# A change to a kernel

A Trainium2 kernel in raw Bass. Each change is traced through the code before it is run; then its result is given, and at the end why.

## The inputs

From the reference program:

~~~python
D_MODEL = 1024
BATCH = 1
SEQ = 256
DEPTH = 1
GRID_W = 64
CTX_LEN = 256
M_HEADS = 8
M_QK_DIM = 64
M_V_DIM = 128
M_QK = M_HEADS * M_QK_DIM
M_V = M_HEADS * M_V_DIM
M_CHUNK = 64
H_HEADS = 8
H_K_DIM = 128
H_V_DIM = 128
H_K = H_HEADS * H_K_DIM
H_V = H_HEADS * H_V_DIM
H_CHUNK = 16
FFN_HIDDEN = 2816
N_MOD = 9
EPS = 1e-6
PROJ_SIZES = (M_QK, M_QK, M_V, M_V, 2 * M_HEADS, 2 * M_HEADS,
              H_K, 2 * H_K, H_V, H_V, D_MODEL, D_MODEL)
DEPTH_2 = 2
D_FF = 2816
NSA_HEADS = 8
NSA_GROUPS = 2
NSA_HPG = NSA_HEADS // NSA_GROUPS
NSA_DH = 64
CMP_BLOCK = 32
CMP_STRIDE = 16
CMP_HIDDEN = 256
SEL_BLOCK = 64
SEL_TOPN = 16
WINDOW = 512
Q_BLOCK = 64
GLA_HEADS = 4
GLA_DK = 128
GLA_DV = 256
GLA_RANK = 16
GLA_TAU = 16.0
GLA_CHUNK = 64
REL_BUCKETS = 32
REL_MAX_DIST = 1024
NEG = -1e30
D_IN = sum(W_IN_SPLITS)
_drawn_inputs = setup_inputs
def setup_inputs(seed=0):
    out = dict(first_inputs(seed))
    for name, value in second_inputs(seed + 1).items():
        if name != "x":
            out[name + "_2"] = value
    return out
def setup_inputs(seed=0):
    import zlib
    import numpy as np
    out = dict(_drawn_inputs(seed))
    spreads = {}
    factors = {'mlstm_norm': 4.247,
     'hgrn_lb_logits': 5.844,
     'hgrn_norm': 2.743,
     'cmp_pos_k_2': 4.309,
     'gla_a_b_2': 2.905,
     'ffn2_norm': 3.015}
    for name, (base, spread) in spreads.items():
        noise = np.random.default_rng([zlib.crc32(name.encode()), seed]).standard_normal(out[name].shape)
        drawn = base * np.exp(spread * noise) if base else spread * noise
        out[name] = jnp.asarray(drawn.astype(out[name].dtype))
    for name, factor in factors.items():
        out[name] = (out[name] * factor).astype(out[name].dtype)
    return out
~~~

## The kernel

This version passes the check below. Parts that the changes do not touch are left out, as marked.

~~~python
import math
import numpy as np
import concourse.bass as bass
from concourse import mybir
from contextlib import ExitStack
F32 = mybir.dt.float32
F32R = mybir.dt.float32r
I32 = mybir.dt.int32
ALU = mybir.AluOpType
ACT = mybir.ActivationFunctionType
AX = mybir.AxisListType
P = 128
D = 1024
KD = D // P
S = 256
ST = S // P
F = 2816
FT = F // P
N = 512
CW = 4
# ... lines 21 to 27 stand in the diff
        def sb(name, shape, dt=F32):
            return ctx.enter_context(nc.sbuf_tensor(name, shape, dt))
        def sem(name):
            return ctx.enter_context(nc.semaphore(name))
        ring = sb("ring", [P, SLOTS, CW, N])
        xT = sb("xT", [P, KD, 2 * S])
        ARENA = 26 * 1024
# ... lines 35 to 37 left out
        def parts(name, at, *shape):
            return nc.alloc_sbuf_tensor_at(name, [P, *shape], F32R, offset=at)
        ring_r = parts("ring_parts", FIRST, SLOTS, CW, N)
        xT_r = parts("xT_parts", AT_XT, KD, 2 * S)
        X = sb("X", [P, 2 * ST, D])
# ... lines 43 to 51 stand in the diff
        ss = sb("ss", [P, 2, 4])
        var = sb("var", [P, 4])
        sd = sb("sd", [P, 4])
        spare = sb("spare", [P, 1])
# ... lines 56 to 62 stand in the diff
            v = arena[0:parts, at:at + size]
            if len(shape) == 2:
                return v.rearrange("p (a b) -> p a b", b=shape[1])
            if len(shape) == 3:
# ... lines 67 to 73 stand in the diff
        xTl_r = parts("xT_low_parts", AT_ARENA + 4 * 13312, KD, 2 * S)
        high = parts("ring_high", AT_ARENA + 4 * 17408, SLOTS, CW * N)
        AT_XN = AT_ARENA + 4 * ARENA + 4 * 2 * ST * D
# ... lines 77 to 82 left out
        both = room(4096, 2, 2, S)
        sil2 = room(5120, 2, S)
        def x_low(nt, k, t_, parts=False):
# ... lines 86 to 88 left out
        H = 8
        wg = room(ARENA - KD * P, KD, P)
# ... lines 91 to 107 left out
        lf = room(15376, 4, 2 * S)
# ... lines 109 to 120 left out
        bF = sb("bF", [P, 33])
# ... lines 122 to 125 left out
        lbl = sb("lbl", [P, 2, 2, H])
# ... lines 127 to 131 left out
        gains2 = sb("gains2", [P, 6, KD])
# ... lines 133 to 162 left out
        pair = [ctx.enter_context(nc.psum_tensor(f"pair{i}", [P, 2, N], F32)) for i in range(4)]
        bank = [pair[i // 2][:, i % 2, :] for i in range(8)]
        acc, trb, misc = bank[0:4], bank[4:6], bank[6:8]
        loaded = [sem(f"chunk_loaded{i}") for i in range(SLOTS)]
        read = [sem(f"chunk_read{i}") for i in range(SLOTS)]
# ... lines 168 to 183 left out
        consts = sem("consts_loaded")
        more_consts = sem("more_consts_loaded")
        acc_full = sem("acc_full")
        evac = [sem(f"evacuated{i}") for i in range(4)]
# ... lines 188 to 193 stand in the diff
        resid = sem("residual_updated")
        squares = sem("squares_of_half_summed")
        var_done = sem("first_half_squares_kept")
# ... lines 197 to 255 left out
        NCH = t["stream"].shape[0]
        block = ctx.enter_context(nc.Block())
        class Count:
            def __init__(self):
                self.block = 0
# ... lines 261 to 271 stand in the diff
            order = []
            for f in range(FT):
                order.append(("up", f))
# ... lines 275 to 279 left out
        def up(v, i, per):
            return v if i is None else v + i * per
        @block.sync
# ... lines 283 to 290 stand in the diff
            for n in range(turns * SLOTS, NCH):
                sp.wait_ge(read[n % SLOTS], n // SLOTS)
                sp.dma_start(ring[:, n % SLOTS], t["stream"][n]).then_inc(loaded[n % SLOTS], 16)
        @block.tensor
        def _(pe):
            c = Count()
            owed = []
            def mm(o, l, r, start, stop, inc=None):
                m = pe.matmul(o, l, r, start=start, stop=stop)
                if inc is not None:
                    m.then_inc(inc, 1)
                elif owed:
                    m.then_inc(owed.pop(), 1)
            def chunk_wait(n, i=None, per=0):
                pe.wait_ge(loaded[n % SLOTS], up(16 * (n // SLOTS + 1), i, 16 * per))
            def bank_wait(n, i=None, per=0):
                if n >= 4:
                    pe.wait_ge(evac[n % 4], up(n // 4, i, per))
# ... lines 309 to 314 left out
            def group_tile(n, ch, first, last, lhs, width, rows=P, i=None, cper=0, nper=0):
                bank_wait(n, i, nper)
                for k in range(KD):
                    if first and k % CW == 0:
                        chunk_wait(ch + k // CW, i, cper)
                    inc = None
                    if k == KD - 1:
                        inc = acc_full
                    elif last and k == CW - 1:
                        inc = read[ch % SLOTS]
                    mm(acc[n % 4][0:rows, 0:width], lhs(k), ring[:, (ch + k // CW) % SLOTS, k % CW, 0:width],
# ... lines 326 to 373 stand in the diff
                        if h == 0:
                            pe.wait_ge(rstd_done, c.rstd + t_ + 1)
                        for j in range(4):
# ... lines 377 to 379 left out
                            if owed and j == 0:
                                m.then_inc(owed.pop(), 1)
# ... lines 382 to 388 left out
            def ffn(nt):
                block_chunk.append(c.chunk)
                T = nt * P
                settled()
                def weights(j, i, width):
                    slot = (c.chunk + j) % SLOTS
                    at = slice(i * width, (i + 1) * width)
                    return ring_r[:, slot].rearrange("p a b -> p (a b)")[:, at], high[:, slot, at]
                def up_tile(j, f):
# ... lines 398 to 400 left out
                    for q in range(4):
                        part, half = divmod(q, 2) if f == 0 else divmod(q, 2)[::-1]
                        if f == 0 and half == 0:
                            pe.wait_ge(x_split, c.split - (0 if part else nt))
                        o = pair[f % 2][:, half, :]
                        for k in range(4 * part, 4 * part + 4):
                            wl, wh = weights(j, 2 * k + half, P)
                            last = half == 1 and k == KD - 1
                            inc = (up4_full if nt == 4 else up_full) if last else None
# ... lines 410 to 421 left out
                def down_tile(j, i):
# ... lines 423 to 428 left out
                    for f, t_, n in passes:
                        gh, gl = (gh4[:, f % 2, :], gl4[:, f % 2, :]) if nt == 4 else (gh2[:, f % 4, :], gl2[:, f % 4, :])
                        if nt == 4 and f == 0 and n == 1 and t_ == 0:
                            pe.wait_ge(prod4_done, c.f + FT)
                        wl, wh = weights(j, 2 * (f % 2) + n, N)
                        ts_ = slice(t_ * P, (t_ + 1) * P)
                        inc = None
                        if f == FT - 1:
                            inc = dn_full
                        elif n == 1 and t_ == nt - 1:
                            inc = g4_read if nt == 4 else g_read
                        mm3(down_bank(nt, t_, n), gh[:, ts_], gl[:, ts_], wl, wh, f == 0, f == FT - 1, inc)
# ... lines 441 to 446 stand in the diff
                c.block += 1
            def down(nt, kt, src):
                for n in range(2):
                    for k in range(kt):
                        q = n * kt + k
                        ch = c.chunk + q // CW
                        if q % CW == 0:
                            chunk_wait(ch)
                        for t_ in range(nt):
                            if k == 0:
                                bank_wait(c.acc + t_)
                            inc = None
                            if k == kt - 1:
                                inc = acc_full
                            elif q % CW == CW - 1 and t_ == nt - 1:
                                inc = read[ch % SLOTS]
                            mm(acc[(c.acc + t_) % 4][:, :], src[:, k, t_ * P:(t_ + 1) * P],
                               ring[:, ch % SLOTS, q % CW, :], k == 0, k == kt - 1, inc)
                            if k == kt - 1 and q % CW == CW - 1 and t_ == nt - 1:
                                owed.append(read[ch % SLOTS])
# ... lines 467 to 473 stand in the diff
                    for n, t_ in enumerate(tiles):
                        group_tile(c.acc, c.chunk, n == 0, n == len(tiles) - 1,
                                   lambda k: src[:, k, t_ * P:(t_ + 1) * P], width)
# ... lines 477 to 484 left out
            def dense_features(lo, hi, jobs=(0, 1, 2, 3), rows=P):
                for m, j in enumerate(jobs):
                    bank_wait(c.acc)
                    last = m == len(jobs) - 1
                    for k in range(KD):
                        if m == 0 and k % CW == 0:
                            chunk_wait(c.chunk + k // CW)
                        inc = acc_full if k == KD - 1 else read[c.chunk % SLOTS] if last and k == CW - 1 else None
# ... lines 493 to 496 left out
                owed.append(read[(c.chunk + 1) % SLOTS])
                c.chunk += 2
# ... lines 499 to 505 stand in the diff
                        m.then_inc(tr_full, 1)
                        c.tr += 1
                pe.wait_ge(tr_out, c.tr)
# ... lines 509 to 682 left out
                def turn(h):
                    pe.wait_ge(ns_w, c.ns + h + 1)
                    if c.ns + h:
                        pe.wait_ge(ns_pa, c.ns + h)
                        pe.wait_ge(ns_pb, c.ns + h)
                    L = Lb[:, h % 2, :]
                    for kind in range(2):
                        for u in range(3):
                            o = kind * 384 + u * P
                            pe.transpose(trb[kind][:, u * P:(u + 1) * P], L[:, o:o + P], ident[:, :])
                    for tt in range(2):
                        m = pe.transpose(trb[tt][0:15, 384:N], L[:, 768 + 16 * tt:783 + 16 * tt], ident[:, :])
                    m.then_inc(ns_t, 1)
# ... lines 696 to 720 left out
            def layer():
# ... lines 722 to 753 left out
                pe.wait_ge(attn_done, c.at)
# ... lines 755 to 789 left out
        def _(act):
            c = Count()
            def step(ins):
                c.seq += 1
                ins.then_inc(act_seq, 1)
# ... lines 795 to 824 stand in the diff
                        act.wait_ge(resid, c.resid - 2 * nt + q + 1)
                    elif source == "products":
                        m = c.acc - 4 + q
                        act.wait_ge(evac[m % 4], m // 4 + 1)
# ... lines 829 to 833 left out
                    if n:
                        c.sd += 1
                        act.wait_ge(var_done, c.sd)
                        act.wait_ge(squares, c.squares)
                        act.activation(sd[:, t_:t_ + 1], ss[:, 1, t_:t_ + 1], ACT.Sqrt,
# ... lines 839 to 844 stand in the diff
                    act.wait_ge(x_turned, c.turned)
                    a, b = a_of(t_), b_of(t_)
# ... lines 847 to 852 left out
            def split(b, j):
                ch = block_chunk[b] + j
                act.wait_ge(loaded[ch % SLOTS], 16 * (ch // SLOTS + 1))
                act.activation(high[:, ch % SLOTS, :],
                               ring[:, ch % SLOTS].rearrange("p a b -> p (a b)"), ACT.Copy).then_inc(high_ready, 1)
            def ffn(nt, then_ffn=False):
                def hidden_high(f):
# ... lines 860 to 862 left out
                    act.activation(gh4[:, f % 2, :], gT[:, f, :], ACT.Copy).then_inc(gh4_done, 1)
                def gate_wide(f):
# ... lines 865 to 867 left out
                    act.activation(sil4[:, f % 2, :], pair[f % 2][:, 0, :], ACT.Silu).then_inc(sil4_done, 1)
                def cross_copy(f):
                    act.wait_ge(up_full, c.f + f + 1)
                    if f >= 2:
                        act.wait_ge(both_done, c.f + f - 1)
                    act.activation(cross[:, f % 2, :, :], pair[f % 2][:, :, S:2 * S], ACT.Copy).then_inc(cross_done, 1)
                def gate(f):
                    act.wait_ge(both_done, c.f + f + 1)
                    if f >= 2:
                        act.wait_ge(g_done, c.f + f - 1)
                    act.activation(sil2[:, f % 2, :], both[:, f % 2, 0, :], ACT.Silu).then_inc(sil_done, 1)
                def ahead(j):
                    if j + 3 < BLOCK:
                        split(c.block, j + 3)
                    elif then_ffn and j + 3 < BLOCK + 2:
                        split(c.block + 1, j + 3 - BLOCK)
                split(c.block, 2)
                for j, (what, i) in enumerate(ffn_order(nt)):
# ... lines 886 to 891 stand in the diff
                            sqrt_table()
                    elif nt == 4:
                        if 2 * i + 2 < FT:
                            hidden_high(2 * i + 2)
# ... lines 896 to 909 stand in the diff
                if nt == 2:
                    c.f += FT
                c.block += 1
                c.resid += 2 * nt
            def mlstm():
# ... lines 915 to 918 left out
                for j in range(4):
                    act.wait_ge(acc_full, c.acc + 1)
                    act.activation(km[:, j, :], acc[c.acc % 4][:, :], ACT.Identity,
                                   bias=bF[:, 4 + j:5 + j]).then_inc(evac[c.acc % 4], 1)
# ... lines 923 to 928 left out
                act.activation(lfr[:, 0:S], lfr[:, 0:S], ACT.Exp, scale=-1.0).then_inc(em_done, 1)
# ... lines 930 to 948 left out
            def lower_bounds():
                act.wait_ge(lb_step, 1)
                act.activation(lbl[:, :, :, :], lbl[:, :, :, :], ACT.Exp).then_inc(lb_step, 1)
# ... lines 952 to 1064 left out
            def layer(l):
# ... lines 1066 to 1076 left out
                for x in range(2):
                    act.wait_ge(acc_full, c.acc + 1)
                    act.activation(hid[:, x, :, 0:30],
                                   acc[c.acc % 4][:, 0:64].rearrange("p (a b) -> p a b", b=32)[:, :, 0:30],
                                   ACT.Silu).then_inc(evac[c.acc % 4], 1)
# ... lines 1082 to 1084 left out
                for g in range(2):
                    for t_ in range(2):
                        act.wait_ge(acc_full, c.acc + 1)
                        act.activation(gm2[:, t_, g * N:(g + 1) * N], acc[c.acc % 4][:, :],
                                       ACT.Sigmoid).then_inc(evac[c.acc % 4], 1)
# ... lines 1090 to 1093 left out
                for j in range(4):
                    act.wait_ge(acc_full, c.acc + 1)
                    act.activation(kh[:, j, 0:S], acc[c.acc % 4][:, 0:S], ACT.Copy).then_inc(evac[c.acc % 4], 1)
# ... lines 1097 to 1101 left out
                def take(dst, n, func=ACT.Copy):
                    act.wait_ge(acc_full, c.acc + 1)
                    g, t_ = divmod(n, 2)
                    act.activation(dst[:, t_, g * N:(g + 1) * N], acc[c.acc % 4][:, :],
                                   func).then_inc(evac[c.acc % 4], 1)
# ... lines 1107 to 1118 left out
                split(c.block, 0)
                split(c.block, 1)
                norm(2, "products", lambda t_: gains2[:, 3 * l + 2, :], lambda t_: None, 2)
# ... lines 1122 to 1132 stand in the diff
            hgrn()
            norm(2, "residual", lambda t_: normA[:, 4, :], lambda t_: modT[:, 32:40, 0], 2)
            ffn(2, True)
# ... lines 1136 to 1141 left out
        def _(dve):
            c = Count()
            def step(ins):
# ... lines 1145 to 1186 stand in the diff
                    dve.tensor_scalar(var[:, t_:t_ + 1], ss[:, 0, t_:t_ + 1], EPS, None,
                                      ALU.add).then_inc(var_done, 1)
                c.squares += 2 * nt
                for t_ in range(nt):
                    c.sd += 1
# ... lines 1192 to 1201 stand in the diff
                    dve.wait_ge(x_whole, c.turned + q + 1)
                    high_, whole = xT_r[:, ks, t_ * P:(t_ + 1) * P], x_low(split, ks, t_)
                    step(dve.tensor_copy(high_, whole))
                    dve.tensor_tensor(out=x_low(split, ks, t_, True), in0=whole, in1=high_,
                                      op=ALU.subtract).then_inc(x_split, 1)
                c.turned += 2 * nt
            def low(b, j):
                slot = (block_chunk[b] + j) % SLOTS
                dve.wait_ge(high_ready, b * BLOCK + j + 1)
                w = ring[:, slot].rearrange("p a b -> p (a b)")
                dve.tensor_tensor(out=ring_r[:, slot].rearrange("p a b -> p (a b)"), in0=w, in1=high[:, slot, :],
                                  op=ALU.subtract).then_inc(low_ready, 1)
            def ffn(nt, update, then_ffn=False):
# ... lines 1215 to 1218 left out
                def ahead(j):
                    if j + 3 < BLOCK:
                        low(c.block, j + 3)
                    elif then_ffn and j + 3 < BLOCK + 2:
                        low(c.block + 1, j + 3 - BLOCK)
# ... lines 1224 to 1231 left out
                def both_sum(f):
                    dve.wait_ge(cross_done, c.f + f + 1)
                    dve.tensor_tensor(out=both[:, f % 2, :, :], in0=pair[f % 2][:, :, 0:S], in1=cross[:, f % 2, :, :],
                                      op=ALU.add).then_inc(both_done, 1)
                def product(f):
                    dve.wait_ge(sil_done, c.f + f + 1)
                    fstep(dve.tensor_tensor(out=gf[:, f % 2, :], in0=sil2[:, f % 2, :], in1=both[:, f % 2, 1, :],
                                            op=ALU.mult))
                    if f >= 4:
                        dve.wait_ge(g_read, c.dn + f - 3)
                    fstep(dve.tensor_copy(gh2[:, f % 4, :], gf[:, f % 2, :]))
                    dve.tensor_tensor(out=gl2[:, f % 4, :], in0=gf[:, f % 2, :], in1=gh2[:, f % 4, :],
                                      op=ALU.subtract).then_inc(g_done, 1)
                low(c.block, 2)
                for j, (what, i) in enumerate(ffn_order(nt)):
# ... lines 1247 to 1252 stand in the diff
                    elif nt == 4:
                        if 2 * i + 2 < FT:
                            hidden_low(2 * i + 2)
# ... lines 1256 to 1265 stand in the diff
                        ahead(j)
                    else:
                        ahead(j)
# ... lines 1269 to 1277 left out
            def gated(slot_of):
                def update(t_, n, src, out_of):
# ... lines 1280 to 1285 left out
                    else:
                        ins.then_inc(evac[out_of % 4], 1)
                        dve.wait_ge(evac[out_of % 4], out_of // 4 + 1)
# ... lines 1289 to 1291 left out
            def evacuate(dst, fn):
                dve.wait_ge(acc_full, c.acc + 1)
                fn(dst, acc[c.acc % 4]).then_inc(evac[c.acc % 4], 1)
                c.acc += 1
            def mlstm():
# ... lines 1297 to 1308 left out
                dve.wait_ge(acc_full, c.acc + 1)
                b = acc[c.acc % 4]
                dve.tensor_scalar(igr, b[0:40, :], bF[0:40, 32:33], None, ALU.add)
                dve.tensor_scalar(zr, b[64:104, :], bF[64:104, 32:33], None,
                                  ALU.add).then_inc(evac[c.acc % 4], 1)
# ... lines 1314 to 1426 left out
            def lower_bounds():
                m = den[:, :, :].rearrange("p a b -> p (a b)")
                dve.tensor_scalar(nbF[:, :], bF[:, :], -1.0, None, ALU.mult)
                step(dve.tensor_tensor(out=lb[:, :, :], in0=lbl[:, :, 0, :], in1=lbl[:, :, 1, :], op=ALU.max))
                dve.tensor_tensor(out=lbl[:, :, :, :].rearrange("p a b c -> p b a c")[:, 0], in0=lbl[:, :, 0, :],
                                  in1=lb[:, :, :], op=ALU.subtract)
                dve.tensor_tensor(out=lbl[:, :, 1, :], in0=lbl[:, :, 1, :], in1=lb[:, :, :],
                                  op=ALU.subtract).then_inc(lb_step, 1)
                dve.wait_ge(lb_step, 2)
                step(dve.tensor_tensor(out=omlb[:, :, :], in0=lbl[:, :, 0, :], in1=lbl[:, :, 1, :], op=ALU.add))
                step(dve.reciprocal(omlb[:, :, :], omlb[:, :, :]))
                step(dve.tensor_tensor(out=lb[:, :, :], in0=lbl[:, :, 0, :], in1=omlb[:, :, :], op=ALU.mult))
                dve.tensor_scalar(omlb[:, :, :], lb[:, :, :], -1.0, 1.0, ALU.mult, ALU.add).then_inc(lb_step, 1)
# ... lines 1440 to 1461 left out
                def collect(l):
                    pair = (trb, misc)[l % 2]
                    c.a += 1
                    dve.wait_ge(lv_a, c.a)
                    if c.p:
                        dve.wait_ge(lv_p, c.p)
                    c.p += 1
                    if LEVELS[l] == P:
                        o = Pl[:, :, 0, P:S] if d == 0 else Pl[:, :, 1, 0:P]
                        dve.tensor_copy(o, pair[0][:, :].rearrange("p (h b) -> p h b", b=P)).then_inc(lv_p, 1)
                    else:
                        for st in range(2):
                            ins = dve.copy_predicated(Pl[:, :, st, st * P:(st + 1) * P],
                                                mask[:, l - 1, :].unsqueeze(1).to_broadcast([P, 4, P]),
                                                pair[st][:, :].rearrange("p (h b) -> p h b", b=P))
                        ins.then_inc(lv_p, 1)
# ... lines 1478 to 1630 left out
            def layer(l):
# ... lines 1632 to 1682 left out
                dve.wait_ge(evac[n % 4], n // 4 + 1)
# ... lines 1684 to 1695 left out
                dve.wait_ge(evac[n % 4], n // 4 + 1)
# ... lines 1697 to 1708 left out
                for g in range(2):
                    for t_ in range(2):
                        part = scratch[:, (2 * g + t_) * N:(2 * g + t_ + 1) * N]
                        cols = slice(g * N, (g + 1) * N)
                        gate = gm2[:, t_, D + g * N:D + (g + 1) * N]
                        evacuate(part, lambda o, b: dve.tensor_tensor(out=o, in0=b[:, :], in1=gate, op=ALU.mult))
                        n = c.acc - 1
                        dve.wait_ge(evac[n % 4], n // 4 + 1)
# ... lines 1717 to 1722 left out
            def block_norm(dst, gain, done):
                for t_ in rstds(2):
                    pass
                for n in range(2):
                    for t_ in range(2):
                        cols = slice(n * N, (n + 1) * N)
# ... lines 1729 to 1739 stand in the diff
            dve.wait_ge(ones_set, 1)
            mlstm()
# ... lines 1742 to 1754 left out
        def _(gp):
# ... lines 1756 to 1766 left out
            gp.dma_start(gateB[:, 1, :], t["fgain"][0:1].to_broadcast([P, D])).then_inc(final_in, 16)
# ... lines 1768 to 1772 left out
            gp.dma_start(TB, bass.AP(t["scratch"].tensor, P - 1, [[H * RW - 1, P], [RW, H], [1, S]])).then_inc(
# ... lines 1774 to 1776 left out
            for n in range(2):
                for t_ in range(2):
                    cols = slice(n * N, (n + 1) * N)
# ... lines 1780 to 1787 stand in the diff
def level_masks():
    p = np.arange(P)
    out = np.zeros((2, P, 7, P), np.float32)
# ... lines 1791 to 1807 left out
def kernel(**inputs):
# ... lines 1809 to 1812 left out
    tiles = []
    def add(w, col_lists):
        for g in groups_of(w, col_lists):
            tiles.extend(g[:, k] for k in range(g.shape[1]))
    halves = [r(0, N), r(N, 2 * N)]
    def add_ffn(w_in, w_out, nt):
        up = [np.concatenate([w_in[:, f * P:(f + 1) * P], w_in[:, F + f * P:F + (f + 1) * P]], 1)
# ... lines 1820 to 1823 left out
        if nt == 2:
            order = []
            for f in range(FT):
                order.append((up, f))
                if f % 2 == 0 and 2 <= f <= FT - 4:
                    order.append((down, f // 2 - 1))
# ... lines 1830 to 1836 stand in the diff
        [0, 512, 512, D, D, 16, 16, D, 2 * D, D, D, D])
    add(w, [Q0 + r(N), K0 + r(N), V0 + r(N), V0 + N + r(N), O0 + r(N), O0 + N + r(N), GM0 + r(N), GM0 + N + r(N)])
# ... lines 1839 to 1867 left out
    wg = np.zeros((D, P), np.float32)
    bg = np.zeros(P, np.float32)
    for n, at in enumerate((I0, I0 + 8, F0, F0 + 8)):
        wg[:, 32 * n:32 * n + 8] = w[:, at:at + 8]
        bg[32 * n:32 * n + 8] = b[at:at + 8]
    bF = np.concatenate([b[Q0:V0], b[HQ0:HI0], bg]).reshape(33, P).T
    bT = np.concatenate([b[V0:I0], b[GM0:GH0], b[GH0:], b[HI0:GM0]])[None]
    stream = np.stack(tiles).reshape(-1, CW, P, N).transpose(0, 2, 1, 3)
    def feat(a):
        return np.moveaxis(a.reshape(*a.shape[:-1], KD, P), -1, 0)
    arrays = {
# ... lines 1879 to 1886 stand in the diff
        "mgain": v["mlstm_norm"],
        "hgain": v["hgrn_norm"],
# ... lines 1889 to 1912 left out
~~~

## The check

Each version is built for the chip and then run in the instruction-level simulator with its race detector on. The run must end, and the outputs must be finite and agree with the reference within bounds. A version can fail by a data race, a semaphore race, a deadlock, NaN or inf, wrong values, a read of memory that it has not written, or a refusal by the build. The simulator fills memory that was never written with NaN and refuses most reads of bytes that still belong to an earlier tile.

## Change 1, to the kernel above

~~~diff
--- before.py
+++ after.py
@@ -21,7 +21,8 @@
 FIRST = 16512
 SLOTS = 4
 EPS = 1e-6
-MODS = (0, 1, 3, 4, 6, 7, 2, 5, 8)
+MODS = ((0, 1), (3, 4), (6, 7), (2, 5), (8,))
+MOD_TILES = 14
 def build(nc, t, out):
     ctx = ExitStack()
     with ctx:
@@ -43,9 +44,8 @@
         xn = sb("xn", [P, 2, D])
         ident = sb("ident", [P, P])
         cT = sb("cT", [P, KD, 2])
-        scT = sb("scT", [P, KD, 2])
         gains = sb("gains", [P, 3, KD])
-        pick = sb("pick", [2, 2, P])
+        pick = sb("pick", [P, 2, P])
         modT = sb("modT", [P, 48, 2])
         normA = sb("normA", [P, 5, KD])
         gateB = sb("gateB", [P, 4, D])
@@ -56,7 +56,7 @@
         rstd = sb("rstd", [P, 4])
         diag = sb("diag", [P, 4, P])
         tmp = sb("tmp", [P, 2, N])
-        modrow = sb("modrow", [2, 2, N])
+        modrow = sb("modrow", [P, 2, N])
         def room(at, *shape, parts=P):
             size = int(np.prod(shape))
             assert at + size <= ARENA
@@ -67,7 +67,9 @@
                 return v.rearrange("p (a b c) -> p a b c", b=shape[1], c=shape[2])
             return v
         gT = room(0, FT, 2 * S)
-        adab = room(0, 18 * N, parts=2)
+        scT = room(16 * N, KD, 32)
+        mod_w = [xn[:, :, :].rearrange("p a (b c) -> p (a b) c", c=N), room(18 * N, CW, N)]
+        adab = [gateB[:, 1 + q // 2, (q % 2) * N:(q % 2 + 1) * N] for q in range(4)] + [tmp[:, 0, :]]
         junk = room(FT * 2 * S, 4, N)
         sil4 = room(FT * 2 * S + D, 2, N)
         xTl = room(13312, KD, 2 * S)
@@ -188,6 +190,14 @@
         tr_full = sem("transposed")
         tr_out = sem("transposed_out")
         sc_done = sem("sc_done")
+        zeroed = sem("unused_rows_zeroed")
+        mod_loaded = [sem(f"modulation_chunk_loaded{i}") for i in range(2)]
+        mod_read = [sem(f"modulation_chunk_read{i}") for i in range(2)]
+        mod_full = sem("modulation_products")
+        mod_row = sem("modulation_rows")
+        mod_turned = sem("modulation_turned")
+        mod_kept = sem("modulation_kept")
+        late_consts = sem("late_consts_loaded")
         bc_full = sem("gate_rows_broadcast")
         bc_out = sem("gate_rows_out")
         mod_done = sem("mod_done")
@@ -261,11 +271,12 @@
                 self.f = self.fstep = self.dn = self.full = self.turn = 0
                 self.chunk = self.acc = self.tr = self.bc = self.resid = self.squares = self.sd = self.rstd = self.turned = self.split = self.seq = 0
                 self.hn = self.y = self.d = self.e = self.g = self.a = self.p = 0
-                self.lf = self.ns = self.layer = self.at = 0
+                self.lf = self.ns = self.layer = self.at = self.mod = 0
         block_chunk = []
         def down_bank(nt, t_, n):
             return bank[4 + t_ if n == 0 else t_] if nt == 4 else bank[4 + 2 * t_ + n]
         BLOCK = FT + FT // 2
+        QUAD = KD
         def ffn_order(nt):
             if nt == 4:
                 return [("up", f) for f in range(FT)] + [("down", i) for i in range(FT // 2)]
@@ -283,8 +294,17 @@
         def _(sp):
             for j in range(SLOTS):
                 sp.dma_start(ring[:, j], t["stream"][j]).then_inc(loaded[j], 16)
-            turns = NCH // SLOTS
-            with sp.Fori(1, turns) as i:
+            turns, whole = NCH // SLOTS, (QUAD + MOD_TILES + 2) // SLOTS + 1
+            for n in range(SLOTS, SLOTS * whole):
+                sp.wait_ge(read[n % SLOTS], n // SLOTS)
+                sp.dma_start(ring[:, n % SLOTS], t["stream"][n]).then_inc(loaded[n % SLOTS], 16)
+                f = n - QUAD - 3
+                if 0 <= f < MOD_TILES:
+                    for s in range(2):
+                        if f:
+                            sp.wait_ge(mod_read[s], f)
+                        sp.dma_start(mod_w[s], t["mods"][2 * f + s]).then_inc(mod_loaded[s], 16)
+            with sp.Fori(whole, turns) as i:
                 for j in range(SLOTS):
                     sp.wait_ge(read[j], i)
                     sp.dma_start(ring[:, j], t["stream"][i * SLOTS + j]).then_inc(loaded[j], 16)
@@ -326,48 +346,56 @@
                        k == 0, k == KD - 1, inc)
                 if last:
                     owed.append(read[(ch + 1) % SLOTS])
+            def quad_part(q, k, w, inc=None):
+                groups = 2 * len(MODS[q])
+                for g in range(groups):
+                    mm(bank[4 + q % 2][32 * g:32 * g + 32, :], scT[:, k, :], w[:, g, :], k == 0, k == KD - 1,
+                       inc if g == groups - 1 else None)
+            def quad_turn(q):
+                pe.wait_ge(mod_row, q + 1)
+                if q:
+                    pe.wait_ge(mod_kept, q)
+                picked = ident[:, :].rearrange("p (a b) -> p a b", b=32)[:, :, 0:2]
+                for j in range(4):
+                    mm(bank[6][:, 8 * j:8 * j + 8], modrow[:, q % 2, j * P:(j + 1) * P], picked, True, True,
+                       mod_turned if j == 3 else None)
+            def gate_row(n):
+                q, g, r = GATE_ROWS[n][:3]
+                pe.wait_ge(mod_row, q + 1)
+                if n == 0:
+                    pe.wait_ge(mod_kept, 3)
+                    pe.wait_ge(late_consts, LATE_CONSTS)
+                if n >= 2:
+                    pe.wait_ge(bc_out, n - 1)
+                rows_ = slice(32 * g, 32 * g + 2)
+                mm(bank[6 + n % 2][:, :], pick[rows_, r, :], modrow[rows_, q % 2, :], True, True, bc_full)
             def modulation():
                 pe.wait_ge(consts, FIRST_CONSTS)
                 pe.wait_ge(sc_done, 1)
-                def rows_of(g, i=None):
-                    group_tile(c.acc + g, c.chunk + 2 * g, True, True, lambda k: scT[:, k, :], N, 2, i, 2, 1)
-                def turn(g, i=None):
-                    pe.wait_ge(evac[g % 4], up(g // 4 + 1, i, 1))
-                    if g >= 2:
-                        pe.wait_ge(tr_out, up(g - 1, i, 4))
-                    for j in range(4):
-                        m = pe.matmul(trb[g % 2][:, 2 * j:2 * j + 2], modrow[:, g % 2, j * P:(j + 1) * P],
-                                      ident[0:2, 0:2], start=True, stop=True)
-                        if j == 0 and owed:
-                            m.then_inc(owed.pop(), 1)
-                    m.then_inc(tr_full, 1)
-                rows_of(0)
-                for g in range(1, 4):
-                    rows_of(g)
-                    turn(g - 1)
-                with pe.Fori(0, 2) as i:
-                    for g in range(4, 8):
-                        rows_of(g, i)
-                        turn(g - 1, i)
-                turn(11)
-                c.acc += 12
-                c.chunk += 24
-                c.tr += 12
-                def spread(g):
-                    n = c.acc + g
-                    pe.wait_ge(evac[n % 4], n // 4 + 1)
-                    for r in range(2 if g < 2 else 1):
-                        if c.bc >= 2:
-                            pe.wait_ge(bc_out, c.bc - 1)
-                        mm(misc[c.bc % 2][:, :], pick[:, r, :], modrow[:, g % 2, :], True, True, bc_full)
-                        c.bc += 1
-                rows_of(0)
-                for g in range(1, 6):
-                    rows_of(g)
-                    spread(g - 1)
-                spread(5)
-                c.acc += 6
-                c.chunk += 12
+                for k in range(KD):
+                    chunk_wait(c.chunk)
+                    quad_part(0, k, ring[:, c.chunk % SLOTS], mod_full if k == KD - 1 else None)
+                    owed.append(read[c.chunk % SLOTS])
+                    c.chunk += 1
+                quad_turn(0)
+            def beside_up(f):
+                for s in range(2 if f < MOD_TILES else 0):
+                    n = 2 * f + s
+                    q, k = 1 + n // KD, n % KD
+                    if k == 0 and q >= 2:
+                        pe.wait_ge(mod_row, q - 1)
+                    pe.wait_ge(mod_loaded[s], 16 * (f + 1))
+                    if q < 4:
+                        quad_part(q, k, mod_w[s], mod_full if k == KD - 1 else None)
+                    else:
+                        quad_part(q, 2 * k, mod_w[s])
+                        quad_part(q, 2 * k + 1, mod_w[s][:, 2:4, :], mod_full if 2 * k + 1 == KD - 1 else None)
+                    owed.append(mod_read[s])
+                if f in (5, 9):
+                    quad_turn((f - 1) // 4)
+                if f in (13, 15, 17, 19):
+                    gate_row(f - 13)
+                    gate_row(f - 12)
             def norm(nt, for_ffn=False):
                 for h in range(2):
                     for t_ in range(nt):
@@ -441,6 +469,8 @@
                     owed.append(read[(c.chunk + j) % SLOTS])
                 for j, (what, i) in enumerate(ffn_order(nt)):
                     (up_tile if what == "up" else down_tile)(j, i)
+                    if nt == 4 and what == "up":
+                        beside_up(i)
                 c.chunk += BLOCK
                 if nt == 2:
                     c.f += FT
@@ -467,7 +497,7 @@
                     c.acc += nt
                 c.chunk += 2 * kt // CW
             def settled():
-                for n in range(c.acc - 4, c.acc):
+                for n in range(max(c.acc - 4, 0), c.acc):
                     pe.wait_ge(evac[n % 4], n // 4 + 1)
             def dense_tokens(groups, tiles, src, width=N):
                 for g in range(groups):
@@ -499,7 +529,8 @@
             def flips(src, tiles, kt):
                 for t_ in tiles:
                     for u in range(kt // 4):
-                        pe.wait_ge(tr_out, c.tr - 1)
+                        if c.tr >= 2:
+                            pe.wait_ge(tr_out, c.tr - 1)
                         for j in range(4):
                             m = pe.transpose(trb[c.tr % 2][:, j * P:(j + 1) * P],
                                              src[:, t_, (4 * u + j) * P:(4 * u + j + 1) * P], ident[:, :])
@@ -795,30 +826,37 @@
                 act.wait_ge(act_seq, c.seq)
             act.dma_start(cT[:, :, :], t["cT"]).then_inc(consts, 16)
             act.dma_start(ident[:, :], t["ident"]).then_inc(consts, 16)
-            act.dma_start(pick[:, :, :], t["pick"]).then_inc(consts, 16)
-            act.dma_start(adab, t["adab"]).then_inc(consts, 16)
-            act.dma_start(gains[:, :, :], t["gains"]).then_inc(more_consts, 16)
-            act.dma_start(bF[:, :], t["bF"]).then_inc(more_consts, 16)
-            act.dma_start(wg, t["wg"]).then_inc(more_consts, 16)
-            act.dma_start(lbl[:, :, :, :], t["lbl"]).then_inc(more_consts, 16)
-            act.dma_start(gains2[:, :, :], t["gains2"]).then_inc(more_consts, 16)
-            act.dma_start(X[:, 0:2, :], t["x"]).then_inc(more_consts, 16)
-            act.dma_start(X[:, 2:4, :], t["ctx"]).then_inc(more_consts, 16)
             def modulation():
                 act.wait_ge(consts, FIRST_CONSTS)
-                act.activation(scT[:, :, :], cT[:, :, :], ACT.Silu).then_inc(sc_done, 1)
-                c.acc += 12
-                for g in range(6):
-                    for r in range(2 if g < 2 else 1):
-                        act.wait_ge(bc_full, c.bc + 1)
-                        slot = 3 if r else g // 2
-                        act.activation(gateB[:, slot, (g % 2) * N:(g % 2 + 1) * N], misc[c.bc % 2][:, :], ACT.Copy,
-                                       scale=1.0 if slot == 1 else 0.5).then_inc(bc_out, 1)
-                        c.bc += 1
-                c.acc += 6
+                act.wait_ge(zeroed, 1)
+                act.activation(scT[:, :, 0:2], cT[:, :, :], ACT.Silu).then_inc(sc_done, 1)
+                act.dma_start(gains[:, :, :], t["gains"]).then_inc(more_consts, 16)
+                act.dma_start(X[:, 0:2, :], t["x"]).then_inc(more_consts, 16)
+                act.dma_start(X[:, 2:4, :], t["ctx"]).then_inc(more_consts, 16)
+                act.wait_ge(zeroed, 3)
+                for g in range(4):
+                    rows_ = slice(32 * g, 32 * g + 2)
+                    act.dma_start(gateB[rows_, 1:3, :], t["adab"][2 * g:2 * g + 2, 0:4 * N]).then_inc(more_consts, 16)
+                for g in range(2):
+                    act.dma_start(tmp[32 * g:32 * g + 2, 0, :], t["adab"][2 * g:2 * g + 2, 4 * N:5 * N]).then_inc(
+                        late_consts, 16)
+                act.dma_start(pick[:, :, :], t["pick"]).then_inc(late_consts, 16)
+                act.dma_start(bF[:, :], t["bF"]).then_inc(late_consts, 16)
+                act.dma_start(wg, t["wg"]).then_inc(late_consts, 16)
+                act.dma_start(lbl[:, :, :, :], t["lbl"]).then_inc(late_consts, 16)
+                act.dma_start(gains2[:, :, :], t["gains2"]).then_inc(late_consts, 16)
+                sqrt_table()
+            def beside_up(f):
+                if f == 1:
+                    lower_bounds()
+                for n in (f - 14, f - 13) if f in (14, 16, 18, 20) else ():
+                    act.wait_ge(bc_full, n + 1)
+                    slot, half, scale = GATE_ROWS[n][3:]
+                    act.activation(gateB[:, slot, half * N:(half + 1) * N], bank[6 + n % 2][:, :], ACT.Copy,
+                                   scale=scale).then_inc(bc_out, 1)
             def sqrt_table():
                 act.activation(spare[:, :], ident[:, 0:1], ACT.Sqrt)
-            def norm(nt, source, a_of=None, b_of=None, split=0):
+            def norm(nt, source, a_of=None, b_of=None, split=0, ahead=None):
                 for q in range(2 * nt):
                     n, t_ = divmod(q, nt)
                     if source == "residual":
@@ -839,6 +877,8 @@
                                        bias=var[:, t_:t_ + 1]).then_inc(sd_done, 1)
                 if a_of is None:
                     return
+                if ahead:
+                    ahead()
                 for q in range(2 * nt):
                     h, t_ = divmod(q, nt)
                     c.turned += 1
@@ -886,6 +926,7 @@
                     if nt == 4 and what == "up":
                         gate_wide(i)
                         ahead(j)
+                        beside_up(i)
                         if i >= FT - 2:
                             hidden_high(i - FT + 2)
                         if i == FT - 1:
@@ -896,14 +937,11 @@
                         ahead(j)
                         if 2 * i + 3 < FT:
                             hidden_high(2 * i + 3)
-                    elif what == "up" and i < FT - 1:
-                        cross_copy(i)
-                        ahead(j)
-                        gate(i)
                     elif what == "up":
                         cross_copy(i)
                         gate(i)
-                        sqrt_table()
+                        if i == FT - 1:
+                            sqrt_table()
                         ahead(j)
                     else:
                         ahead(j)
@@ -1122,11 +1160,9 @@
                 ffn(2, l == 0)
             modulation()
             act.wait_ge(more_consts, MORE_CONSTS)
-            lower_bounds()
-            sqrt_table()
-            split(0, 0)
+            norm(4, "inputs", lambda t_: normA[:, t_ // 2, :], lambda t_: modT[:, 0:8, t_ // 2], 4,
+                 lambda: split(0, 0))
             split(0, 1)
-            norm(4, "inputs", lambda t_: normA[:, t_ // 2, :], lambda t_: modT[:, 0:8, t_ // 2], 4)
             ffn(4)
             norm(4, "residual", lambda t_: normA[:, 2 + t_ // 2, :], lambda t_: modT[:, 16:24, t_ // 2])
             mlstm()
@@ -1145,42 +1181,41 @@
                 c.seq += 1
                 ins.then_inc(dve_seq, 1)
                 dve.wait_ge(dve_seq, c.seq)
+            def quad_row(q):
+                dve.wait_ge(mod_full, q + 1)
+                if q == 4:
+                    dve.wait_ge(late_consts, LATE_CONSTS)
+                rows_ = 32 * 2 * len(MODS[q])
+                dve.tensor_tensor(out=modrow[0:rows_, q % 2, :], in0=bank[4 + q % 2][0:rows_, :],
+                                  in1=adab[q][0:rows_, :], op=ALU.add).then_inc(mod_row, 1)
+            def quad_keep(q):
+                dve.wait_ge(mod_turned, q + 1)
+                dve.tensor_copy(modT[:, 16 * q:16 * q + 16, :].rearrange("p (g j) r -> p g j r", j=4),
+                                bank[6][:, 0:32].rearrange("p (j g r) -> p g j r", j=4, r=2)).then_inc(mod_kept, 1)
+                dve.wait_ge(mod_kept, q + 1)
+                for r in range(2 if q < 2 else 1):
+                    c.mod += 1
+                    dve.scalar_tensor_tensor(out=normA[:, 2 * q + r, :], in0=modT[:, 16 * q + 8:16 * q + 16, r],
+                                             scalar=1.0, in1=gains[:, q, :], op0=ALU.add,
+                                             op1=ALU.mult).then_inc(mod_done, 1)
+                dve.wait_ge(mod_done, c.mod)
             def modulation():
-                dve.wait_ge(consts, FIRST_CONSTS)
-                def row(g, i=None):
-                    n = c.acc + g
-                    dve.wait_ge(acc_full, up(n + 1, i, 4))
-                    a = adab[:, n * N:(n + 1) * N] if i is None else adab[:, bass.ds(i * (4 * N) + n * N, N)]
-                    dve.tensor_tensor(out=modrow[:, n % 2, :], in0=acc[n % 4][0:2, :], in1=a,
-                                      op=ALU.add).then_inc(evac[n % 4], 1)
-                def collect(g, i=None):
-                    dve.wait_ge(tr_full, up(g + 1, i, 4))
-                    at = slice(4 * g, 4 * g + 4) if i is None else bass.ds(i * 16 + 4 * g, 4)
-                    dve.tensor_copy(modT[:, at, :],
-                                    trb[g % 2][:, 0:8].rearrange("p (a b) -> p a b", b=2)).then_inc(tr_out, 1)
-                row(0)
-                for g in range(1, 4):
-                    row(g)
-                    collect(g - 1)
-                with dve.Fori(0, 2) as i:
-                    for g in range(4, 8):
-                        row(g, i)
-                        collect(g - 1, i)
-                collect(11)
-                c.acc += 12
-                c.tr += 12
-                for g in range(6):
-                    if g >= 2:
-                        dve.wait_ge(bc_full, 2 * (g - 1) if g <= 3 else g + 1)
-                    row(g)
-                c.acc += 6
-                dve.wait_ge(tr_out, c.tr)
+                dve.memset(scT[:, :, :], 0.0).then_inc(zeroed, 1)
+                dve.memset(gateB[:, 1:3, :], 0.0).then_inc(zeroed, 1)
+                dve.memset(tmp[:, 0, :], 0.0).then_inc(zeroed, 1)
                 dve.wait_ge(more_consts, MORE_CONSTS)
-                for u, (s, r) in enumerate(((0, 0), (0, 1), (1, 0), (1, 1), (2, 0))):
-                    dve.scalar_tensor_tensor(out=normA[:, u, :], in0=modT[:, (2 * s + 1) * 8:(2 * s + 2) * 8, r],
-                                             scalar=1.0, in1=gains[:, s, :], op0=ALU.add,
-                                             op1=ALU.mult).then_inc(mod_done, 1)
-                dve.wait_ge(mod_done, 5)
+                quad_row(0)
+                quad_keep(0)
+            def beside_up(f):
+                if f == 1:
+                    dve.wait_ge(late_consts, LATE_CONSTS)
+                    lower_bounds()
+                if f in (4, 8, 12):
+                    quad_row(f // 4)
+                if f in (6, 10):
+                    quad_keep((f - 2) // 4)
+                if f == 14:
+                    quad_row(4)
             def rstds(nt):
                 for t_ in range(nt):
                     dve.wait_ge(squares, c.squares + t_ + 1)
@@ -1192,10 +1227,12 @@
                     dve.wait_ge(sd_done, c.sd)
                     step(dve.reciprocal(rstd[:, t_:t_ + 1], sd[:, t_:t_ + 1]))
                     yield t_
-            def norm(nt, split=0):
+            def norm(nt, split=0, ahead=None):
                 for t_ in rstds(nt):
                     dve.tensor_scalar(diag[:, t_, :], ident[:, :], rstd[:, t_:t_ + 1], None,
                                       ALU.mult).then_inc(rstd_done, 1)
+                if ahead:
+                    ahead()
                 for q in range(2 * nt if split else 0):
                     h, t_ = divmod(q, nt)
                     ks = slice(4 * h, 4 * h + 4)
@@ -1247,6 +1284,7 @@
                     if nt == 4 and what == "up":
                         product_wide(i)
                         ahead(j)
+                        beside_up(i)
                         if i >= FT - 1:
                             hidden_low(0)
                             hidden_low(1)
@@ -1256,10 +1294,6 @@
                         ahead(j)
                         if 2 * i + 3 < FT:
                             hidden_low(2 * i + 3)
-                    elif what == "up" and i < FT - 1:
-                        both_sum(i)
-                        ahead(j)
-                        product(i)
                     elif what == "up":
                         both_sum(i)
                         product(i)
@@ -1729,11 +1763,8 @@
                         dve.scalar_tensor_tensor(out=dst[:, t_, cols], in0=X[:, t_, cols], scalar=rstd[:, t_:t_ + 1],
                                                  in1=gain[:, cols], op0=ALU.mult, op1=ALU.mult).then_inc(done, 1)
             modulation()
-            dve.wait_ge(bc_out, 8)
-            lower_bounds()
-            low(0, 0)
+            norm(4, 4, lambda: low(0, 0))
             low(0, 1)
-            norm(4, 4)
             ffn(4, gated(lambda t_: 0 if t_ < 2 else 3))
             norm(4)
             dve.memset(ones[:, :], 1.0).then_inc(ones_set, 1)
@@ -1780,8 +1811,11 @@
                     gp.wait_ge(out_done, 2 * n + t_ + 1)
                     gp.dma_start(out[0, t_ * P:(t_ + 1) * P, cols], xn[:, t_, cols]).then_inc(stored, 16)
             gp.wait_ge(stored, 64)
-FIRST_CONSTS = 16 * 4
+FIRST_CONSTS = 16 * 2
 MORE_CONSTS = 16 * 7
+LATE_CONSTS = 16 * 7
+GATE_ROWS = [(3, h, 0, 0, h, 0.5) for h in range(2)] + [(3, h, 1, 3, h, 0.5) for h in range(2)] + \
+            [(3, 2 + h, 0, 1, h, 1.0) for h in range(2)] + [(4, h, 0, 2, h, 0.5) for h in range(2)]
 LAYER = 16 * 5
 MASK_FLOOR = -1e25
 SEGMENTS = ((0, 128), (128, 384), (384, 512), (512, 768), (768, 775), (784, 799))
@@ -1830,7 +1864,16 @@
             order += [(down, FT // 2 - 2), (down, FT // 2 - 1)]
         for of, i in order:
             tiles.extend(of[i][:, k] for k in range(CW))
-    add(v["ada_w"][0], [m * D + h for m in MODS for h in halves])
+    ada = [np.concatenate([v["ada_w"][0][:, m * D:(m + 1) * D] for m in mods], 1).reshape(KD, P, -1, N)
+           .transpose(0, 2, 1, 3) for mods in MODS]
+    tiles.extend(ada[0].reshape(-1, P, N))
+    mods = np.concatenate([a.reshape(-1, CW, P, N) for a in ada[1:]]).transpose(0, 2, 1, 3)
+    biases = [np.concatenate([v["ada_b"][0][m * D:(m + 1) * D] for m in ms] + [np.zeros(2 * D, np.float32)])[:2 * D]
+              .reshape(4, N) for ms in MODS]
+    pick = np.zeros((P, 2, P), np.float32)
+    for g in range(4):
+        for i in range(2):
+            pick[32 * g + i, i] = 1
     add_ffn(v["ffn1_w_in"][0], v["ffn1_w_out"][0], 4)
     w, b = v["mix_w_in"][0], v["mix_b_in"][0]
     Q0, K0, V0, O0, I0, F0, HQ0, HF0, HI0, HG0, GM0, GH0 = np.cumsum(
@@ -1879,8 +1922,9 @@
         "stream": stream,
         "cT": feat(np.stack([v["c"][0], v["c_ctx"]])).transpose(0, 2, 1),
         "ident": np.eye(P, dtype=np.float32),
-        "pick": np.repeat(np.eye(2, dtype=np.float32)[:, :, None], P, 2),
-        "adab": np.repeat(np.concatenate([v["ada_b"][0][m * D:(m + 1) * D] for m in MODS])[None], 2, 0),
+        "mods": mods,
+        "pick": pick,
+        "adab": np.repeat(np.concatenate(biases, 1), 2, 0),
         "gains": feat(np.stack([v["ffn1_norm"][0], v["mix_norm"][0], v["ffn2_norm"][0]])),
         "bF": bF,
         "bT": bT,
~~~

### Trace

1. Diff, in order.
   - `MODS` becomes five groups, with `MOD_TILES = 14`.
   - `scT` moves to arena 8192, `pick` and `modrow` get 128 partitions, and `mod_w` is `xn` plus arena 9216.
   - `adab` becomes views of `gateB` slots 1 and 2 and of `tmp`. New semaphores appear.
   - SP unrolls n = 4..27 and adds the `mods` loads.
   - PE gets `quad_part` (banks 4/5), `quad_turn` (bank 6), `gate_row` (banks 6/7) and `beside_up`; `settled` and `flips` get guards.
   - ACT splits its constant DMAs, writes `gateB` beside the ups, and does `split(0, 0)` inside norm. The narrow ffn order changes.
   - DVE mirrors this with memsets, `quad_row`, `quad_keep` and `low(0, 0)` inside norm.
   - The host repacks weights, biases and pick.

2. Host layout. `ada` for a pair has shape (8, 4, P, N) with group g = 2·member + half. Quad 0 gives 8 chunks, which equals `QUAD`. Quads 1 to 3 give 24 tiles and quad 4 gives 8·2/4 = 4, so 28 = 2·14. For quad 4, tile k holds input blocks 2k and 2k+1 in columns 0:2 and 2:4, which is what the two `quad_part` calls take.

3. Turning. `quad_turn` puts modrow row 32g+r, column 128j+p, at bank 6 column 8j+2g+r. `quad_keep` reads (j g r) and writes modT 16q+4g+j. Quad 0 therefore gives shift at 0:8 and scale at 8:16, and `normA` reads 16q+8. The order is right. The moving view is [P,4,2] against eight output columns, equal in count; the Trainium skill does not say how a builder treats that.

4. Are unused rows finite? M = 32 with columns 2..31 of `scT` zeroed, so each quadrant is fully written. `adab` rows come from memset `gateB` or `tmp`, then row pairs by DMA after `act.wait_ge(zeroed, 3)`. `rows_` is 128, or 64 for q = 4, and `tmp` gets two groups. The bias array is (8, 5N) with rows 2g, 2g+1 equal to group g. The `gateB` DMA is [2,2,1024] from [2,2048], equal counts again. No NaN source remains.

5. Constant counts. FIRST is 2 DMAs. MORE is gains, x, ctx and 4 bias DMAs = 7. LATE is 2 + pick, bF, wg, lbl, gains2 = 7. All match. Does ACT read `bF` in mlstm unordered? DVE waits `LATE_CONSTS` at f = 1 before lower bounds, and ACT's `wait_ge(lb_step, 1)` follows that. PE waits on them in `gate_row(0)`.

6. Arena overlap. `gT` covers 0..11264. `scT` (8192..8448) is tile f = 16; `mod_w[1]` (9216..11264) is tiles 18..21. The last modulation tile is read at PE f = 13. `gT` 16 is written only after up 16 is full, later in PE order, and matmuls complete in program order. So neither is overwritten early. `mod_w[0]` is `xn`; its first load comes at n = 11, after chunk 7 is read. The left-out lines hold the other names placed at `AT_XN`.

7. SP first trips. `whole` = 24//4+1 = 7, so n = 4..27. n = 11 waits read[3] ≥ 2, meaning chunk 7. That increment is owed and popped by `quad_turn(0)`'s first matmul. Then f = 0 loads both tiles. n = 12 waits for chunk 8 (up 0), then `mod_read[s]` ≥ 1. `mod_read[0]` is popped in s = 1's first matmul, `mod_read[1]` by the next uninstrumented matmul of up 1, whose chunk 9 is already loaded. Is there a cycle? Chunks run three ahead of the modulation load, so none. A middle trip, f = 6 at n = 17, waits chunk 13, which is up 5; beside_up(6) comes later. The last trip is f = 13, n = 24. `Fori(7, turns)` continues at n = 28.

8. PSUM 4/5 trips. q = 1 starts in bank 5 at f = 0, after up 0 waited on full `x_split`, hence after ACT's norm reads. q = 2 starts at f = 4 in bank 4 and waits `mod_row` ≥ 1. q = 3 at f = 8 needs 2, produced by DVE at f = 4. q = 4 at f = 12 needs 3, produced at f = 8. Each start clears bits in its own bank × quadrant only, so four groups may be open together. Column starts 0, 32, 64, 96 are legal.

9. modrow. `quad_row(2)` overwrites slot 0 after DVE passed `mod_turned` 1; `quad_row(3)` after keep(1) at f = 6; `quad_row(4)` at f = 14 after keep(2) at f = 10. Gate rows of q = 3 read slot 1, which is not written again. PE f = 5 waits `mod_row` 2, issued by DVE at f = 4; keep(1) at f = 6 waits on PE's f = 5. No cycle.

10. Gate rows. PE issues n = 0,1 at 13, up to 6,7 at 19; ACT drains at 14, 16, 18, 20. n ≥ 2 waits `bc_out` ≥ n−1, so the bank's former row is drained. That also separates different row tiles in one bank, which the Trainium skill's PSUM page warns can collide. n = 6 waits `mod_row` 5 from DVE f = 14. `gateB` slot 2 is overwritten at f = 20, after `quad_row(3)`; slot 1 at f = 18, after `quad_row(1)`. Both follow through `mod_row` and `bc_full`.

11. Removed `dve.wait_ge(bc_out, 8)`: does the ffn update read `gateB` unordered, and does down write banks 6/7 too early? ACT at i = 20 runs `beside_up(20)` before `hidden_high(0)`, which increments `gh4_done`. The down tile consumes gh4; its wait is in left-out lines, but it must precede that read. ScalarE is FIFO, so gate copies precede, and `dn_full` carries this to DVE. Bank 4's last reader is covered by `mod_row` 5.

12. Lower bounds at f = 1. DVE raises `lb_step` to 1 after product_wide(1); ACT reaches it after gate_wide(1) and split of chunk 12, which DVE's low needed already. ACT raises it to 2, then DVE ends at 3. No cycle. `m` from `den` has no use in the printed part; where `den` lies is left out.

13. norm with ahead. ACT finishes all square roots, then splits chunk 8, loaded once chunk 4 is read. DVE's low(0,0) follows its rstds; high_ready stays in order 1, 2.

14. Narrow ffn. ACT and DVE now both finish tile i before ahead. At up 4, product waits `g_read` 1 from down 0 at j = 3, whose low half was made at ahead(0). No cycle.

15. Counters start at acc = 0, tr = 0. `settled` and `flips` are guarded against negative values; other such users are in left-out lines.

16. Weighing: no fault was followed to failure. The riskiest access is `mod_w[1]`/`scT` lying under `gT`, closed by PE order up to f = 13 against gT 16; next is banks 6/7 at the down start, covered by ACT's order before `hidden_high(0)`. Residual risk is in operand shape checks and hidden aliases. The forecast is a pass.

Verdict before the run: it passes the check (chance of passing: 73 in 100).

### Result

The version passed the check. It also gave the right result on a Trainium2 chip.

## Why change 1 passed

A near version failed with a data race:

~~~text
PsumBankConflict: PSUM bank conflict (core 0): PE WRITE(pair3) and the earlier PE WRITE(pair3) both use PSUM bank 6, partitions 0-31, and nothing orders them: the earlier instruction is PE instruction #36 and engine PE is only synchronized with PE instructions through #32. PSUM collision: two Tensor Engine matmuls from different row tiles (stationary operands at SBUF partitions 0 and 32, tiling mode 32x128) write the same PSUM bank quadrant (partitions 0-127 and 0-127) without ordering. The PE array runs different row tiles of one tiling mode concurrently; on trn2 this is NRT error 1004 (PSUM_COLLISION) at 4 or more fp32 columns per matmul and silently wrong sums at 1-2 columns.
[cut]
~~~

From that version to this one:

~~~diff
--- before.py
+++ after.py
@@ -356,10 +356,8 @@
                 if q:
                     pe.wait_ge(mod_kept, q)
-                for g in range(4):
-                    rows_ = slice(32 * g, 32 * g + 2)
-                    for j in range(4):
-                        at = 2 * (4 * g + j)
-                        mm(bank[6][:, at:at + 2], modrow[rows_, q % 2, j * P:(j + 1) * P], ident[rows_, rows_],
-                           True, True, mod_turned if (g, j) == (3, 3) else None)
+                picked = ident[:, :].rearrange("p (a b) -> p a b", b=32)[:, :, 0:2]
+                for j in range(4):
+                    mm(bank[6][:, 8 * j:8 * j + 8], modrow[:, q % 2, j * P:(j + 1) * P], picked, True, True,
+                       mod_turned if j == 3 else None)
             def gate_row(n):
                 q, g, r = GATE_ROWS[n][:3]
@@ -1193,6 +1191,6 @@
             def quad_keep(q):
                 dve.wait_ge(mod_turned, q + 1)
-                dve.tensor_copy(modT[:, 16 * q:16 * q + 16, :],
-                                bank[6][:, 0:32].rearrange("p (a b) -> p a b", b=2)).then_inc(mod_kept, 1)
+                dve.tensor_copy(modT[:, 16 * q:16 * q + 16, :].rearrange("p (g j) r -> p g j r", j=4),
+                                bank[6][:, 0:32].rearrange("p (j g r) -> p g j r", j=4, r=2)).then_inc(mod_kept, 1)
                 dve.wait_ge(mod_kept, q + 1)
                 for r in range(2 if q < 2 else 1):
~~~

The easiest place to break was `quad_turn`, where four turned products share bank 6 with no wait between them. Here each one takes `modrow[:, q % 2, j * P:(j + 1) * P]` as its stationary operand: all 128 partitions, hence one row tile for every `j`. `picked` selects columns 32g and 32g+1, so one product yields all eight columns for its `j`.

The near version looped over `g` with `modrow[rows_, ...]` starting at partitions 0, 32, 64 and 96, all into bank 6. Its message reports exactly that: stationary operands at partitions 0 and 32, mode 32x128, bank 6, nothing ordering them. The pair is likely a `g = 0` product and a `g = 1` product. The deciding rule, that different row tiles may not write one PSUM bank together, stands in both the message and the Trainium skill's PSUM page; TensorE program order does not suffice.

Using the full height makes the unused rows count in the sum. The zero memsets of `scT`, `gateB` slots 1 and 2 and `tmp` keep them finite. `quad_keep` reads `(j g r)` to match the new column order.

`gate_row` still changes row tile within a bank, from `g = 0` at n = 2 to `g = 2` at n = 4, but `pe.wait_ge(bc_out, n - 1)` drains the earlier row first.

The trace in hindsight. The forecast was right. Step 10 came nearest: it applied the row-tile rule to `gate_row` and closed it with `bc_out`. For `quad_turn`, where the near version broke, steps 3 and 4 proved the column order and the finite rows but never said that the full 128-row operand leaves only one row tile. Step 16 ranked the arena overlap and the start of the down tiles higher. The pass settles step 3's doubt about `picked` against eight output columns. Steps 6, 11, 12 and 15 leaned in part on left-out lines: the names at `AT_XN`, the wait on `gh4_done`, the place of `den`, and other counter users.

To carry over. When small-height matmuls replace or join others in one PSUM bank, list the start partition of each stationary operand: two different row tiles of one tiling mode that write one bank quadrant need a wait or an explicit drain between them, or can be replaced by one full-height product over rows known to be finite.
